# A change to a kernel

A Trainium2 kernel in raw Bass. Each change is traced through the code before it is run; then its result is given, and at the end why.

## The inputs

From the reference program:

~~~python
D_MODEL = 1024
BATCH = 1
SEQ = 256
DEPTH = 1
HG_HEADS = 4
HG_DK = 128
HG_DV = 128
HG_KEY_WIDTH = HG_HEADS * HG_DK
HG_WIDTH = HG_HEADS * HG_DV
HG_CHUNK = 64
MB_HEADS = 8
MB_DH = 64
MB_WIDTH = MB_HEADS * MB_DH
MB_BLOCK = 256
MB_TOPK = 3
MB_QCHUNK = 16
REL_BUCKETS = 32
REL_MAX_DIST = 128
N_GROUPS = 4
EXPERTS_PER_GROUP = 8
N_EXPERTS = N_GROUPS * EXPERTS_PER_GROUP
TOP_K = 2
EXPERT_HIDDEN = 512
MOE_BLOCK = 128
DN_ALPHA = (2.0 * DEPTH) ** 0.25
DN_BETA = (8.0 * DEPTH) ** -0.25
NORM_EPS = 1e-5
IN_SIZES = (HG_KEY_WIDTH, HG_KEY_WIDTH, HG_WIDTH, HG_WIDTH, MB_WIDTH, MB_WIDTH, MB_WIDTH, D_MODEL, D_MODEL)
IN_COLS = sum(IN_SIZES)
DEPTH_2 = 2
FOX_HEADS = 8
FOX_HEAD_DIM = 64
DIFF_HEADS = 4
DIFF_HEAD_DIM = 64
DIFF_V_DIM = 2 * DIFF_HEAD_DIM
FOX_WIDTH = FOX_HEADS * FOX_HEAD_DIM
DIFF_WIDTH = DIFF_HEADS * DIFF_V_DIM
MIX_WIDTH = FOX_WIDTH + DIFF_WIDTH
D_FF = 2816
Q_BLOCK = 128
ROPE_THETA = 10000.0
FFN_RES_WEIGHT = 0.5
IN_COLS_2 = int(sum(IN_SPLITS))
def setup_inputs(seed=0):
    out = dict(first_inputs(seed))
    for name, value in second_inputs(seed + 1).items():
        if name != "x":
            out[name + "_2"] = value
    return out
def setup_inputs(seed=0):
    import zlib
    import numpy as np
    out = dict(_drawn_inputs(seed))
    spreads = {}
    factors = {'lb_logits': 3.875,
     'hg_norm_g': 2.798,
     'rel_bias': 3.114,
     'b_group': 4.058,
     'b_expert': 4.35,
     'ffn1_norm_2': 4.287,
     'lambda_q1_2': 4.528,
     'diff_subln_2': 17.005,
     'ffn2_norm_2': 5.815,
     'final_norm_2': 7.493,
     'mix_norm_2': 2.973,
     'lambda_q2_2': 3.714,
     'lambda_k2_2': 3.305}
    for name, (base, spread) in spreads.items():
        noise = np.random.default_rng([zlib.crc32(name.encode()), seed]).standard_normal(out[name].shape)
        drawn = base * np.exp(spread * noise) if base else spread * noise
        out[name] = __import__('jax').numpy.asarray(drawn.astype(out[name].dtype))
    for name, factor in factors.items():
        out[name] = (out[name] * factor).astype(out[name].dtype)
    return out
~~~

## The kernel

This version passes the check below. Parts that the changes do not touch are left out, as marked.

~~~python
import math
from contextlib import ExitStack
import numpy as np
import concourse.bass as bass
from concourse import mybir
# ... lines 6 to 11 stand in the diff
P = 128
T = 256
TT = T // P
D = 1024
KB = D // P
HG_HEADS = 4
SUB = 16
NSUB = T // SUB
MB_HEADS = 8
DH = 64
BUCKETS = 32
MAX_DIST = 128
GROUPS = 4
PER_GROUP = 8
EXPERTS = GROUPS * PER_GROUP
# ... lines 27 to 34 left out
NEG = -1e30
PER_SLOT = 24
SLOT = PER_SLOT * P
# ... lines 38 to 44 left out
T_BLOCKS = 36
# ... lines 46 to 49 left out
EXPERT_PAIRS = EXPERT_SLOTS // 2
WIN = 32
# ... lines 52 to 66 left out
WINDOWS = T // WIN
# ... lines 68 to 70 left out
FIRST_UNITS = 22
LAYER_UNITS = len(MIX_ORDER)
# ... lines 73 to 79 stand in the diff
          "rel": 8, "final": 8, "layers": LAYERS * 29}
LAYER_PARAMS = {"ffn1": 8, "mix": 8, "ffn2": 8, "subln": 1, "lam": 4}
ROWS = {"b_router": ROUTED}
def offsets(widths):
    at, out = 0, {}
# ... lines 85 to 88 left out
PAIRS = KB // 2
# ... lines 90 to 93 left out
def projection_units():
    blocks = [("t", i) for i in range(0, T_BLOCKS, 2)]
# ... lines 96 to 108 left out
EXPERT_SETS = 3
ROUNDS = EXPERTS // EXPERT_SETS
# ... lines 111 to 116 stand in the diff
FIRST_H = KB + PAIRS + 2 + KB
class Chain:
# ... lines 119 to 124 left out
    def mark(self, instruction):
        instruction.then_inc(self.sem, 1)
        self.n += 1
    def wait(self):
        self.eng.wait_ge(self.sem, self.n)
# ... lines 130 to 134 left out
def program(nc, x_in, first_w, moe_w, layer_w, consts_in, late_in, iota_in, params_in, rows_in, b_v_in, out):
    ctx = ExitStack()
    with ctx:
        def sb(name, shape, dt=F32):
            return ctx.enter_context(nc.sbuf_tensor(name, shape, dt))
        def overlaid(name, shape, before, parts, after):
            with nc.sbuf_tensor(name, shape, F32) as first:
# ... lines 142 to 149 left out
        def S(name):
            if name not in sems:
                sems[name] = ctx.enter_context(nc.semaphore(name))
            return sems[name]
        c_at, c_n = offsets(CONSTS)
        late_at, late_n = offsets(LATE)
        p_at, p_n = offsets(PARAMS)
# ... lines 157 to 159 left out
        params = sb("params", [P, p_n])
# ... lines 161 to 163 left out
        x_t = sb("x_t", [P, KB, T])
        h_t = sb("h_t", [P, KB, T])
        sq = sb("sq", [P, KB, T])
        stat = sb("stat", [P, 4, T])
        vtok, hid_vtok = overlaid("vtok", [P, TT, D], 0, {"hid_vtok": (4, 2, T)}, 0)
# ... lines 169 to 174 stand in the diff
        negb = negb_tile[:, 0:4]
        norm_cols = sb("norm_cols", [P, 4 * KB + 2])
# ... lines 177 to 182 left out
        r_tok = sb("r_tok", [P, TT])
        mean_tok = sb("mean_tok", [P, 2 * TT + 1])
        negmean, negmean_scaled, eps_col = mean_tok[:, 0:TT], mean_tok[:, TT:2 * TT], mean_tok[:, 2 * TT:]
# ... lines 186 to 208 left out
        mq, mk, grow, bias = one["mq"], one["mk"], one["grow"], one["bias"]
# ... lines 210 to 216 left out
        AREA_SLOTS = EXPERT_SLOTS * SLOT
        iota, picked = area[:, AREA_SLOTS:AREA_SLOTS + WINDOWS * P], area[:, AREA_SLOTS + WINDOWS * P:AREA_SLOTS + 10 * P]\
            .rearrange("p (s n) -> p s n", s=2)
        after_sums = sq[:, :, :].rearrange("p k t -> p (k t)")
        share, picked_t, y = (after_sums[:, i * T:(i + 1) * T].rearrange("p (s n) -> p s n", s=2) for i in range(3))
# ... lines 222 to 230 left out
        routing = probs[:, 0:2, :, :].rearrange("p r a t -> p (r a t)")
        counts_t = probs[0:EXPERTS, 2, :, :].rearrange("p a t -> p (a t)")
        passes_of, more_of = counts_t[:, 0:1], counts_t[:, 8:8 + WINDOWS]
# ... lines 234 to 245 left out
        bank = ctx.enter_context(nc.psum_tensor("bank", [P, 8, 512], F32))
        ps = [bank[:, i, :] for i in range(8)]
# ... lines 248 to 283 left out
        def const(name, parts=P):
            at, n = c_at[name]
            return consts[0:parts, at:at + n]
# ... lines 287 to 289 left out
        def param(name, i, n=1, parts=P):
            at = p_at[name][0] + i
            return params[0:parts, at:at + n]
# ... lines 293 to 320 left out
        def wide_before(value):
            return PAIRS * (2 if value > 2 else value - 1) + PAIRS * sum(v % 3 == 1 for v in range(4, value))
# ... lines 323 to 374 left out
        def settled(eng):
            eng.sem_inc(S("waits_passed"), 1)
# ... lines 377 to 388 left out
        ones, ident = const("ones"), const("ident")
# ... lines 390 to 497 left out
        def _(pool):
# ... lines 499 to 537 left out
            def scaled(layer, f):
                for c in range(CHUNKS):
# ... lines 540 to 542 left out
                    pool.tensor_tensor(up, up, stat[:, 3, :], ALU.mult).then_inc(S("up_scaled"), 1)
# ... lines 544 to 548 left out
            pool.tensor_tensor(sq[:, 0, :], sq[:, 0, :], sq[:, 1, :], ALU.add).then_inc(S("folded"), 1)
            pool.wait_ge(S("wide_done"), PAIRS)
# ... lines 551 to 558 stand in the diff
                by = stat[:, 2:3, :].to_broadcast([P, 2, T])
                own.mark(pool.tensor_tensor(x_t[:, pair, :], x_t[:, pair, :], by, ALU.mult))
            own.wait()
            for p in range(PAIRS):
                pair = slice(2 * p, 2 * p + 2)
                shift = stat[:, 1:2, :].to_broadcast([P, 2, T])
                own.mark(pool.tensor_tensor(x_t[:, pair, :], x_t[:, pair, :], shift, ALU.add))
            own.wait()
# ... lines 567 to 572 stand in the diff
            for layer in range(LAYERS):
                if layer:
# ... lines 575 to 582 left out
        def _(pe):
            def half(bank, i, parts=P):
                return ps[bank][0:parts, i * T:(i + 1) * T]
            def spread_factor(bank, n):
                pe.wait_ge(S("factor_ready"), n + 1)
                for j in range(TT):
                    m = pe.matmul(ps[bank][:, T + j * P:T + (j + 1) * P], r_tok[:, j:j + 1].to_broadcast([P, P]), ident,
# ... lines 590 to 605 stand in the diff
                    for k in (4 + 2 * i, 5 + 2 * i):
                        for j in range(TT):
                            last = pe.matmul(ps[1][:, j:j + 1], h_t[:, k, j * P:(j + 1) * P], ones[:, 0:1],
                                             start=i == j == 0 and k == 4, stop=k == KB - 1, skip_group_check=True)
                last.then_inc(S("sum_ready"), 1)
                def weighted_squares(blocks):
                    for k in blocks:
                        pe.matmul(half(4, 0), gain_squared[:, k:k + 1].to_broadcast([P, P]), sq[:, k, :],
# ... lines 614 to 619 stand in the diff
                for _ in range(n):
                    pe.matmul(half(bank, 0), ident, consts[:, 0:T], start=True, stop=True)
# ... lines 622 to 625 left out
            def score(n):
# ... lines 627 to 630 left out
                for j in range(TT):
                    for unit in range(2):
                        rows_of = slice(DH * unit, DH * (unit + 1))
                        last = pe.matmul(ps[2 + unit][:, SEEN[j]], mq[rows_of, n, j * P:(j + 1) * P],
                                         mk[rows_of, n, 0:(j + 1) * P], start=True, stop=True)
                last.then_inc(S("score_done"), 1)
            def turn(n):
# ... lines 638 to 640 left out
                for unit in range(2):
                    for i in range(3):
                        last = pe.transpose(ps[6 + unit][:, i * P:(i + 1) * P],
                                            seen[:, 2 * (n % 2) + unit, i * P:(i + 1) * P], ident)
                last.then_inc(S("turned"), 1)
            def values(n):
# ... lines 647 to 652 left out
                for i in range(TT):
                    for unit in range(2):
                        at = 512 + (2 * n + unit) * DH
                        last = pe.matmul(ps[5][DH * unit:DH * (unit + 1), i * P:T], vtok[:, i, at:at + DH],
# ... lines 657 to 659 left out
            def diagonal(d):
                pe.wait_ge(S("band_p_ready"), d + 1)
                for h in range(HG_HEADS):
                    last = pe.matmul(ps[4][WIN * h:WIN * (h + 1), 0:T], const("one_row")[:, WIN - 1 - d:2 * WIN - 1 - d],
# ... lines 664 to 848 left out
            for j in range(2, KB):
# ... lines 850 to 853 left out
                for k in range(KB):
                    last = out_block(j, k)
# ... lines 856 to 879 left out
            squares_summed(KB - 1).then_inc(S("sum_ready"), 2)
            logits_of(KB - 2)
            logits_of(KB - 1).then_inc(S("logits_done"), 1)
            for j in range(TT):
                for k in range(KB):
                    last = pe.transpose(ps[4 + 2 * j + k // 4][:, k % 4 * P:(k % 4 + 1) * P],
                                        x_t[:, k, j * P:(j + 1) * P], ident)
            last.then_inc(S("x_tok_done"), 1)
# ... lines 888 to 894 left out
            def combine(start, told=None):
                for side in range(2):
                    for g in range(GROUP):
                        rows_of = slice(WIN * g, WIN * (g + 1))
                        m = pe.matmul(half(4 + g, side), y[rows_of, side, :], share_t[rows_of, :],
# ... lines 900 to 910 stand in the diff
            pe.matmul(ps[3][:, EXPERTS:2 * EXPERTS], ones, assigned[:, 0, :], start=True, stop=False)
            pe.matmul(ps[3][:, EXPERTS:2 * EXPERTS], strict, assigned[:, 1, :], start=False, stop=True)
# ... lines 913 to 923 stand in the diff
                    if at % SLOT < D:
                        pe.wait_ge(S("last_slot_full"), 16)
                elif at % (2 * SLOT) < D:
                    singles = 16 if m // 2 == 0 and not (isinstance(turn, int) and turn == 0) else 0
# ... lines 928 to 933 stand in the diff
                settled(pe)
                for j in range(TT):
                    for g in range(GROUP):
                        m = pe.matmul(ps[2][WIN * g:WIN * (g + 1), 0:T], pick[:, j, :],
# ... lines 938 to 956 stand in the diff
                        m = pe.matmul(ps[0][WIN * g:WIN * (g + 1), 0:T], tokens, weights[:, T * g:T * (g + 1)],
                                      start=k == 0, stop=k == KB - 1)
# ... lines 959 to 965 left out
                    pe.reg_mov(passes_end, pe.value_load(meta[0:1, 0:1], min_val=1, max_val=WINDOWS))
# ... lines 967 to 972 stand in the diff
                pe.wait_ge(S("hid_ready"), nth)
                settled(pe)
                pe.transpose(ps[1][:, 0:P], two["hid"], ident).then_inc(S("hid_turned"), 1)
                pe.wait_ge(S("hid_t_ready"), nth)
                settled(pe)
                for k in range(4):
                    weights = expert_weights(held, (KB + k) * D, rounds, last)
                    tokens = two["hid_t"][:, k * WIN:(k + 1) * WIN]
# ... lines 981 to 986 left out
            def expert(turn, held, last=False):
                packed = pe.value_load(meta[0:1, bass.ds(EXPERT_SETS * turn + held, 1)], min_val=1,
                                       max_val=16 * (EXPERTS + ASSIGNED // WIN) + WINDOWS)
                before, passes = packed // 16, packed % 16
                with pe.Fori(0, passes) as w:
                    expert_pass(before + w + 1, turn, held, last)
# ... lines 993 to 995 left out
            for held in range(1, EXPERT_SETS):
                expert(0, held)
# ... lines 998 to 1006 stand in the diff
                pe.wait_ge(S("sq_summed"), value - 1)
                pe.matmul(half(norm_bank(value), 0), ones, sq[:, 0, :], start=True, stop=True).then_inc(S("sum_ready"), 1)
# ... lines 1009 to 1013 left out
            def last_sums(p):
# ... lines 1015 to 1021 left out
                if p == PAIRS - 1:
                    m.then_inc(S("sum_ready"), 1)
# ... lines 1024 to 1249 left out
        def _(act):
# ... lines 1251 to 1254 left out
            def squares(waited, value):
                for p in range(PAIRS):
                    act.wait_ge(S(waited), PAIRS * (value - 1) + p + 1)
                    settled(act)
                    pair = slice(2 * p, 2 * p + 2)
                    act.activation(sq[:, pair, :], x_t[:, pair, :], ACT.Square).then_inc(S("sq_ready"), 1)
# ... lines 1261 to 1421 left out
            split_hi(21)
            act.activation(lbs[:, 1:2], lbs[:, 4:5], ACT.Sqrt)
# ... lines 1424 to 1448 stand in the diff
                settled(act)
                act.copy(picked, ps[2][:, 0:T].rearrange("p (s n) -> p s n", s=2)).then_inc(S("picked_ready"), 1)
                act.wait_ge(S("up_done"), nth)
# ... lines 1452 to 1456 left out
                act.wait_ge(S("share_turned"), nth)
                settled(act)
# ... lines 1459 to 1465 stand in the diff
                before, passes = packed // 16, packed % 16
                with act.Fori(0, passes) as w:
                    expert_pass(before + w + 1)
# ... lines 1469 to 1475 stand in the diff
                if q >= LAYERS * LAYER_SLOTS:
                    return
# ... lines 1478 to 1481 left out
                act.copy(hi_of(q)[:, cols], ring[:, PLACES[q % len(PLACES)], cols]).then_inc(S("hi_a_ready"), 1)
            def hi_b(q):
                if has_b(q) and q < LAYERS * LAYER_SLOTS:
                    cols = b_part(q)
                    act.copy(hi_of(q)[:, cols], ring[:, PLACES[q % len(PLACES)], cols]).then_inc(S("hi_b_ready"), 1)
# ... lines 1487 to 1492 left out
            def square(p):
                pair = slice(2 * p, 2 * p + 2)
                act.activation(sq[:, pair, :], x_t[:, pair, :], ACT.Square).then_inc(S("sq_ready"), 1)
            def pair_hi(value, p):
                act.wait_ge(S("x_updates"), PAIRS * (1 + value) + p + 1)
# ... lines 1498 to 1501 left out
            def mixed_tokens_hi(value, q_before):
                for p in range(PAIRS):
                    act.wait_ge(S("x_updates"), PAIRS * (1 + value) + p + 1)
# ... lines 1505 to 1671 left out
                    hi_a(q)
                    hi_b(q)
# ... lines 1674 to 1680 stand in the diff
                act.activation(h_hi[:, k, :], h_t[:, k, :], ACT.Identity, bias=first_bias[:, k:k + 1])\
                    .then_inc(S("h_hi_ready"), 1)
# ... lines 1683 to 1689 left out
        def _(dve):
            own = Chain(dve, S("dve_own"))
            tt, ts, stt = dve.tensor_tensor, dve.tensor_scalar, dve.scalar_tensor_tensor
            def over(a, n, where=1):
                v = a.unsqueeze(where)
                return v.to_broadcast([*v.shape[:where], n, *v.shape[where + 1:]])
            def scores_in(n):
# ... lines 1697 to 1701 left out
                for unit in range(2):
                    for j in range(TT):
                        m = dve.tensor_tensor_reduce(out=seen[:, first + unit, SEEN[j]], in0=ps[2 + unit][:, SEEN[j]],
                                                     in1=bias[:, 2 * n + unit, P * (1 - j):T], scale=1.0,
                                                     scalar=-3e38, op0=ALU.add, op1=ALU.max,
                                                     accum_out=small[:, first + unit, 0, j:j + 1])
# ... lines 1708 to 1776 left out
            def tokens_lo(value, k):
                dve.wait_ge(S("h_hi_ready"), FIRST_H + KB * (value - 1) + k + 1)
                if value == 1:
                    stt(h_lo[:, k, :], h_t[:, k, :], first_bias[:, k:k + 1], h_hi[:, k, :].bitcast(F32),
                        ALU.add, ALU.subtract).then_inc(S("h_ready"), 1)
                    return
                stt(h_lo[:, k, :], x_t[:, k, :], norm_gain(value, k), h_hi[:, k, :].bitcast(F32),
                    ALU.mult, ALU.subtract).then_inc(S("h_ready"), 1)
# ... lines 1785 to 1793 left out
            def lo_b(q):
                if has_b(q) and q < LAYERS * LAYER_SLOTS:
                    cols = b_part(q)
                    dve.wait_ge(S("hi_b_ready"), b_parts(q))
                    tt(lo_of(q)[:, cols], ring[:, PLACES[q % len(PLACES)], cols], hi_of(q)[:, cols].bitcast(F32),
                       ALU.subtract).then_inc(S("lo_b_ready"), 1)
# ... lines 1800 to 1805 left out
            def factor_of_tokens(bank, sums, n):
                dve.wait_ge(S("sum_ready"), sums)
                ts(r_tok[:], ps[bank][:, 0:TT], 1.0 / D, EPS, ALU.mult, ALU.add).then_inc(S("var_ready"), 1)
                dve.wait_ge(S("std_ready"), n + 1)
                dve.reciprocal(r_tok[:], r_tok[:]).then_inc(S("factor_ready"), 1)
                dve.wait_ge(S("factor_spread"), min(n, 3) + 1)
            def half_of(bank):
                return ps[bank][:, 0:T]
# ... lines 1814 to 1823 stand in the diff
                    tt(h_t[:, 4 + 2 * i:6 + 2 * i, :], a, b, ALU.add).then_inc(S("folded"), 1)
                lo_a(0, slice(D, PART_A * P))
                dve.wait_ge(S("sum_ready"), 4)
                ts(r_tok[:], ps[1][:, 0:TT], 1.0 / D, EPS, ALU.mult, ALU.add).then_inc(S("var_ready"), 1)
                dve.wait_ge(S("std_ready"), 3)
                dve.reciprocal(r_tok[:], r_tok[:]).then_inc(S("factor_ready"), 1)
# ... lines 1830 to 1840 left out
            def first_factor():
                dve.wait_ge(S("sum_ready"), 5)
# ... lines 1843 to 1845 left out
                tt(stat[:, 1, :], stat[:, 1, :], stat[:, 2, :], ALU.mult).then_inc(S("var_ready"), 1)
# ... lines 1847 to 1849 left out
            def residual_scaled(p):
                pair = x_t[:, 2 * p:2 * p + 2, :]
                tt(pair, pair, over(stat[:, 2, :], 2), ALU.mult).then_inc(S("scaled"), 1)
            dve.wait_ge(S("x_loaded"), 16)
            for k in range(KB):
# ... lines 1855 to 1857 left out
                tt(wide_lo(k), x_t[:, k, :], wide_hi(k).bitcast(F32), ALU.subtract).then_inc(S("h_ready"), 1)
# ... lines 1859 to 2079 left out
            own(ts(negmean, total, -1.0 / D, None, ALU.mult))
            own(tt(r_tok[:], total, negmean, ALU.mult))
            tt(r_tok[:], r_tok[:], ps[1][:, 0:TT], ALU.add).then_inc(S("var_ready"), 1)
# ... lines 2083 to 2094 stand in the diff
                own(tt(key, values, over(best, values.shape[2], 2), ALU.is_equal))
                own(tt(key, key, over(rev, TT), ALU.mult))
                own(dve.tensor_reduce(rank, key, AX.X, ALU.max))
                own(tt(where, key, over(rank, values.shape[2], 2), ALU.is_equal))
# ... lines 2099 to 2102 left out
            own.wait()
            for j in range(TT):
                own.mark(stt(logits[:, j, :], logits[:, j, :], r_tok[:, j:j + 1], router_bias, ALU.mult, ALU.add))
            tt(negmean_scaled, negmean, r_tok[:], ALU.mult).then_inc(S("factor_ready"), 1)
# ... lines 2107 to 2152 stand in the diff
                tt(two["hid"], two["sg"], ps[0][:, P:2 * P], ALU.mult).then_inc(S("hid_ready"), 1)
# ... lines 2154 to 2176 stand in the diff
            def expert(e):
                packed = dve.value_load(meta[0:1, bass.ds(e, 1)], min_val=1,
                                        max_val=16 * (EXPERTS + ASSIGNED // WIN) + WINDOWS)
                before, passes_r = packed // 16, packed % 16
                with dve.Fori(0, passes_r) as w:
                    first = nc.s_assert_within(w * P, 0, (WINDOWS - 1) * P,
                                               skip_runtime_bounds_check_because="an expert has at most T tokens")
# ... lines 2184 to 2193 stand in the diff
                for i in range(2):
                    m = tt(lams[0:DH, i:i + 1], gain(layer, "lam", 2 * i)[0:DH], gain(layer, "lam", 2 * i + 1)[0:DH],
# ... lines 2196 to 2198 left out
            def swiglu(layer, f):
# ... lines 2200 to 2208 left out
                for c in range(CHUNKS):
# ... lines 2210 to 2215 left out
                    tt(sg, sg, stat[:, 3, :], ALU.mult).then_inc(S("gate_scaled"), 1)
# ... lines 2217 to 2227 left out
                    tt(hid_lo, hid, hid_hi.bitcast(F32), ALU.subtract).then_inc(S("hid_made"), 1)
                for j in range(KB):
                    p = j // 2
                    if not at and j == 1:
                        dve.wait_ge(S("x_updates"), 3 * PAIRS)
# ... lines 2233 to 2417 left out
            own.wait()
            dve.wait_ge(S("gain_applied"), PAIRS - 1)
            for p in range(PAIRS):
                pair = h_t[:, 2 * p:2 * p + 2, :]
                tt(pair, pair, over(ps[0][:, T:2 * T], 2), ALU.mult).then_inc(S("h_made"), 1)
def constant_tables():
    idx = np.arange(P)
    t = np.arange(T)
    bucket = np.arange(T, dtype=np.int64)
    half = BUCKETS // 2
# ... lines 2428 to 2430 left out
    bucket = np.where(bucket < half, bucket, np.minimum(log_part, BUCKETS - 1))
# ... lines 2432 to 2435 left out
    tables = {
        "ident": np.eye(P), "ones": np.ones((P, P)), "tri": idx[:, None] <= idx[None, :],
# ... lines 2438 to 2445 stand in the diff
        "lam_init": np.tile(np.array([[v, 1.0 - v] for v in init]).reshape(1, -1), (P, 1)),
    }
# ... lines 2448 to 2453 left out
    iota = np.tile((1 + WIN * np.arange(WINDOWS)[:, None, None] + np.arange(WIN)[None, None, :]
# ... lines 2455 to 2462 left out
def slots(a, n):
    full = np.zeros((P, n * SLOT), np.float32)
# ... lines 2465 to 2475 left out
def layouts(i):
    w, b = i["w_in"][0], i["b_in"][0]
    at = {}
    first = 0
    for name, n in (("q", 512), ("f", 512), ("v", 512), ("g", 512), ("mq", 512), ("mk", 512), ("mv", 512),
                    ("ga", 1024), ("gb", 1024)):
        at[name] = slice(first, first + n)
        first += n
    early, later = ("q", "f", "g"), ("mq", "mk", "ga", "gb")
    blocks = slots(flat(*[sub_blocks(w[:, at[n]]) for n in ("q", "f", "mq", "mk", "g", "ga", "gb")]), T_BLOCKS // 3)
# ... lines 2486 to 2495 left out
        both = flat(up, down).reshape(P, EXPERT_PAIRS, 2 * SLOT)
# ... lines 2497 to 2500 left out
        for first, name in ((0, "ffn1"), (FFN2_AT, "ffn2")):
# ... lines 2502 to 2507 left out
        w2 = i["w_in_2"][n]
# ... lines 2509 to 2532 left out
    params = np.concatenate([
        b_in, columns(i["lb_logits"][0]), columns(i["lb_logits"][1]), columns(i["hg_norm_g"][0]),
        columns(i["ln1_g"][0]), columns(i["ln1_b"][0]), columns(i["ln2_g"][0]), columns(i["ln2_b"][0]),
        rel, columns(i["final_norm_2"]), *per_layer], axis=1)
# ... lines 2537 to 2539 left out
    consts, late, iota = constant_tables()
# ... lines 2541 to 2555 left out
~~~

## The check

Each version is built for the chip and then run in the instruction-level simulator with its race detector on. The run must end, and the outputs must be finite and agree with the reference within bounds. A version can fail by a data race, a semaphore race, a deadlock, NaN or inf, wrong values, a read of memory that it has not written, or a refusal by the build. The simulator fills memory that was never written with NaN and refuses most reads of bytes that still belong to an earlier tile.

## Change 1, to the kernel above

~~~diff
--- before.py
+++ after.py
@@ -6,6 +6,7 @@
 F32 = mybir.dt.float32
 F32R = mybir.dt.float32r
 I32 = mybir.dt.int32
+U32 = mybir.dt.uint32
 ALU = mybir.AluOpType
 ACT = mybir.ActivationFunctionType
 AX = mybir.AxisListType
@@ -73,7 +74,7 @@
 LOCAL = T
 SEEN = (slice(0, P), slice(P, 3 * P))
 CONSTS = {"ident": P, "ones": P, "tri": P, "tri_strict": P, "band": SUB * SUB,
-          "blk": P // SUB, "one_row": 2 * WIN - 1, "rev_group": GROUPS, "rev_expert": EXPERTS, "bucket": T,
+          "blk": P // SUB, "one_row": 2 * WIN - 1, "rev_group": GROUPS, "fold": P, "expert": EXPERTS, "bucket": T,
           "lam_init": 2 * LAYERS, "full": WINDOWS, "pack": EXPERTS}
 LATE = {"cos": T, "sin": T, "causal": 3 * P, "fbias": LAYERS * 8}
 PARAMS = {"b_in": T_BLOCKS, "lb": 8, "hg_g": 4, "ln1_g": 8, "ln1_b": 8, "ln2_g": 8, "ln2_b": 8,
@@ -111,6 +112,7 @@
 LAST_EXPERTS = EXPERTS % EXPERT_SETS
 FIRST_FULL = [len(range(i, FIRST_SLOTS, FIRST_RAW)) if i < FIRST_RAW else 1 for i in range(len(PLACES))]
 THIRDS = 3
+BEST = 8
 FIRST_UNREAD = 8
 THIRD = SLOT // THIRDS
 FIRST_SPLIT = FIRST_SLOTS + 2 * (THIRDS - 1)
@@ -169,6 +171,7 @@
         probs, hid_probs = overlaid("probs", [P, 4, TT, T], 0, {"hid_probs": (4, 2, T)}, 0)
         probs_t, hid_probs_t = overlaid("probs_t", [P, 2, TT, T], 0, {"hid_probs_t": (2, 2, T)}, 0)
         small = sb("small", [P, 4, 4, TT])
+        y_sum = sb("y_sum", [P, 1])[:, :]
         meta = sb("meta", [1, 2 * EXPERTS], I32)
         lbs = sb("lbs", [P, 24])
         negb_tile = sb("negb", [P, 12])
@@ -551,8 +554,20 @@
             pool.dma_start(iota, iota_in).then_inc(S("iota_loaded"), 16)
             pool.wait_ge(S("sum_ready"), 2)
             pool.memset(y, 0.0)
+            pool.memset(y_sum, 0.0)
             pool.memset(share_t, 0.0).then_inc(S("combine_zero"), 1)
-            pool.wait_ge(S("spread_copied"), 1)
+            def table(at, n):
+                return routing[:, at:at + TT * n].rearrange("p (j n) -> p j n", j=TT)
+            e1, e2, second_share, shares = table(192, EXPERTS), table(256, EXPERTS), table(384, EXPERTS), \
+                table(832, EXPERTS)
+            pgrp, den, w1, w2, second = (routing[:, a:a + TT] for a in (614, 620, 622, 624, 960))
+            pool.wait_ge(S("den_made"), 1)
+            own(pool.tensor_tensor(w1, pgrp, den, ALU.mult))
+            own.mark(pool.tensor_tensor(shares, e1, w1.unsqueeze(2).to_broadcast([P, TT, EXPERTS]), ALU.mult))
+            own(pool.tensor_tensor(w2, w1, second, ALU.mult))
+            own(pool.tensor_tensor(second_share, e2, w2.unsqueeze(2).to_broadcast([P, TT, EXPERTS]), ALU.mult))
+            pool.tensor_tensor(shares, shares, second_share, ALU.add).then_inc(S("shares_made"), 1)
+            pool.wait_ge(S("norm_copied"), 2)
             pool.wait_ge(S("select_ready"), 1)
             for p in range(PAIRS):
                 pair = slice(2 * p, 2 * p + 2)
@@ -567,6 +582,12 @@
             for k in range(KB):
                 m = pool.tensor_scalar(x_t[:, k, :], x_t[:, k, :], param("ln1_g", k), param("ln1_b", k),
                                        ALU.mult, ALU.add)
+            m.then_inc(S("x_by_pool"), 1)
+            pool.wait_ge(S("norm_copied"), 3)
+            for p in range(PAIRS):
+                pair = slice(2 * p, 2 * p + 2)
+                mean = stat[:, 1:2, :].to_broadcast([P, 2, T])
+                m = pool.tensor_tensor(x_t[:, pair, :], x_t[:, pair, :], mean, ALU.add)
             m.then_inc(S("x_by_pool"), 1)
             pool.wait_ge(S("x_updates"), 2 * PAIRS)
             pool.dma_start(three["late"], late_in).then_inc(S("late_loaded"), 16)
@@ -590,16 +611,12 @@
                                   start=True, stop=True)
                 m.then_inc(S("factor_spread"), 1)
             def second_norm_sums():
-                for p in range(PAIRS):
-                    pe.wait_ge(S("x_updates"), PAIRS + p + 1)
-                    for k in (2 * p, 2 * p + 1):
-                        last = pe.matmul(half(0, 0), ones, x_t[:, k, :], start=k == 0, stop=k == KB - 1)
-                last.then_inc(S("sum_ready"), 1)
-                for p in range(PAIRS):
-                    pe.wait_ge(S("centred"), p + 1)
-                    for k in (2 * p, 2 * p + 1):
+                def weighted_sum(blocks):
+                    for k in blocks:
                         pe.matmul(half(5, 0), gain_bias[:, k:k + 1].to_broadcast([P, P]), x_t[:, k, :],
                                   start=k == 0, stop=k == KB - 1)
+                pe.wait_ge(S("x_updates"), 2 * PAIRS)
+                weighted_sum(range(KB - 2))
                 keep_clock(1)
                 for i in range(2):
                     pe.wait_ge(S("folded"), 2 + i)
@@ -614,6 +631,7 @@
                                   start=k == 0, stop=k == KB - 1)
                 weighted_squares(range(2))
                 spread_factor(1, 2)
+                weighted_sum(range(KB - 2, KB))
                 weighted_squares(range(2, KB))
                 pe.matmul(ps[6][:, 0:1], ones, bias_sum, start=True, stop=True).then_inc(S("sum_ready"), 1)
             def keep_clock(n, bank=3):
@@ -900,11 +918,8 @@
                                       start=start and side == 0, stop=True, skip_group_check=True)
                         if told and side:
                             m.then_inc(S(told), 1)
-            pe.wait_ge(S("x_tok_ready"), 1)
-            pe.wait_ge(S("combine_zero"), 1)
-            combine(True)
             keep_clock(2, 0)
-            pe.wait_ge(S("assigned_ready"), 1)
+            pe.wait_ge(S("routing_ready"), 1)
             assigned = routing[:, 0:TT * EXPERTS].rearrange("p (j e) -> p j e", j=TT)
             strict = const("tri_strict")
             pe.matmul(ps[3][:, 0:EXPERTS], strict, assigned[:, 0, :], start=True, stop=True)
@@ -913,11 +928,13 @@
             pe.matmul(ps[3][0:EXPERTS, P:P + 1], assigned[:, 0, :], ones[:, 0:1], start=True, stop=False)
             pe.matmul(ps[3][0:EXPERTS, P:P + 1], assigned[:, 1, :], ones[:, 0:1], start=False, stop=True)\
                 .then_inc(S("counts_done"), 1)
-            keep_clock(1, 0)
-            pe.wait_ge(S("counts_ready"), 1)
+            pe.wait_ge(S("norm_copied"), 1)
+            pe.wait_ge(S("combine_zero"), 1)
+            combine(True)
+            pe.wait_ge(S("routing_ready"), 2)
             pe.matmul(ps[0][0:1, 320:320 + EXPERTS], passes_of[:, 0:1], const("pack", EXPERTS), start=True, stop=True)
             pe.matmul(ps[0][0:1, 352:352 + EXPERTS], passes_of[:, 0:1], strict[0:EXPERTS, 0:EXPERTS],
-                      start=True, stop=True).then_inc(S("starts_done"), 1)
+                      start=True, stop=True).then_inc(S("counts_done"), 1)
             def expert_weights(held, at, turn, last):
                 m = EXPERT_SLOTS * held + at // SLOT
                 if last and at // SLOT == EXPERT_SLOTS - 1:
@@ -928,6 +945,9 @@
                     pe.wait_ge(pair_full[m // 2], 32 + singles + 16 * turn)
                     settled(pe)
                 return moe_slot(m)[:, at % SLOT:at % SLOT + D]
+            def expert_means():
+                return pe.matmul(ps[3][:, T:T + 1], const("fold"), y_sum,
+                                 start=True, stop=True)
             def expert_pass(nth, turn, held, last):
                 pe.wait_ge(S("share_t_ready"), nth)
                 pe.wait_ge(S("select_ready"), nth)
@@ -938,19 +958,23 @@
                                       x_tok[:, j, T * g:T * (g + 1)], start=j == 0, stop=j == TT - 1)
                 m.then_inc(S("picked_done"), 1)
                 if turn is FIRST_PASS:
-                    pe.wait_ge(S("spread_copied"), 1)
-                    keep_clock(2, 1)
+                    pe.wait_ge(S("norm_copied"), 2)
+                    keep_clock(1, 1)
                 pe.wait_ge(S("picked_ready"), nth)
                 settled(pe)
                 for side in range(2):
                     m = pe.transpose(ps[1][:, P * (1 + side):P * (2 + side)], picked[:, side, :], ident)
                 m.then_inc(S("picked_turned"), 1)
+                pe.wait_ge(S("y_summed"), nth)
+                settled(pe)
+                expert_means().then_inc(S("y_mean_done"), 1)
                 if turn is FIRST_PASS:
-                    keep_clock(3, 0)
-                pe.wait_ge(S("picked_t_ready"), nth)
-                settled(pe)
+                    keep_clock(1, 0)
                 rounds = 0 if turn is FIRST_PASS else turn
                 for k in range(KB):
+                    if k % 4 == 0:
+                        pe.wait_ge(S("picked_t_ready" if k else "picked_front_ready"), nth)
+                        settled(pe)
                     weights = expert_weights(held, k * D, rounds, last)
                     tokens = picked_t[:, k % 2, k // 2 * WIN:(k // 2 + 1) * WIN]
                     for g in range(GROUP):
@@ -967,6 +991,8 @@
                 pe.wait_ge(S("y_ready"), nth)
                 settled(pe)
                 combine(False)
+                pe.wait_ge(S("share_ready"), nth)
+                settled(pe)
                 for j in range(TT):
                     m = pe.transpose(ps[2][:, T + j * P:T + (j + 1) * P], share[:, j, :], ident)
                 m.then_inc(S("share_turned"), 1)
@@ -998,9 +1024,16 @@
             with pe.Fori(1, ROUNDS) as turn:
                 for held in range(EXPERT_SETS):
                     expert(turn, held)
+            pe.wait_ge(S("x_by_pool"), 1)
+            for k in range(KB):
+                m = pe.matmul(half(0, 1), ones, x_t[:, k, :], start=k == 0, stop=k == KB - 1)
+            m.then_inc(S("sum_ready"), 1)
+            pe.wait_ge(S("norm_copied"), 3)
             for held in range(LAST_EXPERTS):
                 expert(ROUNDS, held, held == LAST_EXPERTS - 1)
             pe.wait_ge(S("moe_done"), 1)
+            expert_means().then_inc(S("last_mean_done"), 1)
+            pe.wait_ge(S("moe_done"), 2)
             combine(False, "wide_done")
             second_norm_sums()
             def norm_sum(value):
@@ -1424,25 +1457,28 @@
             squares("x_updates", 1)
             act.wait_ge(S("var_ready"), 2)
             act.activation(r_tok[:], r_tok[:], ACT.Sqrt, bias=eps_col, scale=1.0 / D).then_inc(S("std_ready"), 1)
+            act.activation(lbs[:, 1:2], lbs[:, 4:5], ACT.Exp)
             act.wait_ge(S("factor_ready"), 2)
             act.wait_ge(S("x_tok_done"), 1)
-            for j in range(TT):
-                for i in range(2):
-                    m = act.activation(vtok[:, j, i * 512:(i + 1) * 512], ps[4 + 2 * j + i][:, :], ACT.Identity,
-                                       bias=negmean_scaled[:, j:j + 1], scale=r_tok[:, j:j + 1])
-            m.then_inc(S("x_tok_ready"), 1)
-            act.wait_ge(S("group_shifted"), 1)
+            act.wait_ge(S("shifted"), 1)
             shifted = routing[:, 896:896 + TT * GROUPS]
-            act.activation(shifted, shifted, ACT.Exp).then_inc(S("group_exp"), 1)
-            act.wait_ge(S("second_shifted"), 1)
+            act.activation(shifted, shifted, ACT.Exp).then_inc(S("exp_made"), 1)
+            def token_part(j, i):
+                return act.activation(vtok[:, j, i * 512:(i + 1) * 512], ps[4 + 2 * j + i][:, :], ACT.Identity,
+                                      bias=negmean_scaled[:, j:j + 1], scale=r_tok[:, j:j + 1])
+            token_part(0, 0)
+            token_part(0, 1)
+            token_part(1, 0)
+            act.wait_ge(S("shifted"), 2)
             second = routing[:, 960:960 + TT]
-            act.activation(second, second, ACT.Exp).then_inc(S("second_exp"), 1)
+            act.activation(second, second, ACT.Exp).then_inc(S("exp_made"), 1)
+            token_part(1, 1).then_inc(S("norm_copied"), 1)
             act.wait_ge(S("factor_spread"), 2)
-            act.copy(stat[:, 1:3, :], ps[1].rearrange("p (i t) -> p i t", i=2)).then_inc(S("spread_copied"), 1)
-            act.wait_ge(S("starts_done"), 1)
+            act.copy(stat[:, 1:3, :], ps[1].rearrange("p (i t) -> p i t", i=2)).then_inc(S("norm_copied"), 1)
+            act.wait_ge(S("counts_done"), 2)
             act.copy(meta[0:1, :], ps[0][0:1, 320:320 + 2 * EXPERTS]).then_inc(S("meta_ready"), 1)
             act.activation(lbs[:, 1:2], lbs[:, 4:5], ACT.Silu)
-            act.sem_inc(S("y_ready"), 1)
+            act.sem_inc(S("y_summed"), 1)
             act.sem_inc(S("share_t_ready"), 1)
             def expert_pass(nth, passes_end=None):
                 act.wait_ge(S("picked_done"), nth)
@@ -1459,7 +1495,8 @@
                 act.copy(share_t, ps[2][:, T:2 * T]).then_inc(S("share_t_ready"), 1)
                 act.wait_ge(S("down_done"), nth)
                 settled(act)
-                act.copy(y, ps[3][:, 0:T].rearrange("p (s n) -> p s n", s=2)).then_inc(S("y_ready"), 1)
+                act.activation(y, ps[3][:, 0:T].rearrange("p (s n) -> p s n", s=2), ACT.Copy, accum_out=y_sum)\
+                    .then_inc(S("y_summed"), 1)
             def expert(e):
                 packed = act.value_load(meta[0:1, bass.ds(e, 1)], min_val=1,
                                         max_val=16 * (EXPERTS + ASSIGNED // WIN) + WINDOWS)
@@ -1469,7 +1506,11 @@
             passes_end = act.alloc_register("first_passes")
             with act.Fori(0, passes_end) as w:
                 expert_pass(w + 1, passes_end)
-            with act.Fori(1, EXPERTS) as e:
+            with act.Fori(1, EXPERTS - LAST_EXPERTS) as e:
+                expert(e)
+            act.wait_ge(S("sum_ready"), 3)
+            act.activation(stat[:, 1, :], ps[0][:, T:2 * T], ACT.Copy, scale=-1.0 / D).then_inc(S("norm_copied"), 1)
+            with act.Fori(EXPERTS - LAST_EXPERTS, EXPERTS) as e:
                 expert(e)
             act.copy(lbs[:, 0:1], lbs[:, 4:5]).then_inc(S("moe_done"), 1)
             def hi_a(q):
@@ -1674,7 +1715,8 @@
             hi_a(0)
             hi_a(1)
             table_for_root()
-            squares("centred", 1)
+            act.wait_ge(S("wide_done"), wide_before(2) + PAIRS)
+            squares("x_updates", 2)
             root("var_ready", 3, r_tok[:], r_tok[:], "std_ready")
             for k in range(KB):
                 act.wait_ge(S("scaled"), k + 1)
@@ -1814,10 +1856,6 @@
             def second_norm():
                 dve.wait_ge(S("x_updates"), 2 * PAIRS)
                 lo_a(0, slice(0, D))
-                dve.wait_ge(S("sum_ready"), 3)
-                for p in range(PAIRS):
-                    pair = x_t[:, 2 * p:2 * p + 2, :]
-                    stt(pair, over(ps[0][:, 0:T], 2), -1.0 / D, pair, ALU.mult, ALU.add).then_inc(S("centred"), 1)
                 for i in range(2):
                     dve.wait_ge(S("sq_ready"), PAIRS + 2 * i + 2)
                     a, b = sq[:, 4 * i:4 * i + 2, :], sq[:, 4 * i + 2:4 * i + 4, :]
@@ -2083,12 +2121,14 @@
             def table(at, n):
                 return routing[:, at:at + TT * n].rearrange("p (j n) -> p j n", j=TT)
             logits, e1, e2 = table(64, ROUTED), table(192, EXPERTS), table(256, EXPERTS)
-            masked, keyed, rank_of = table(320, EXPERTS), table(384, EXPERTS), table(448, EXPERTS)
+            masked, rank_of = table(320, EXPERTS), table(448, EXPERTS)
             shares = table(832, EXPERTS)
             chosen, keyed_g, shifted = table(512, GROUPS), table(544, GROUPS), table(896, GROUPS)
             penalty = table(576, GROUPS)
             gmax, rank, gsum, pgrp = (routing[:, a:a + TT] for a in (608, 610, 612, 614))
-            top1, top2, den, w1, w2 = (routing[:, a:a + TT] for a in (616, 618, 620, 622, 624))
+            den = routing[:, 620:622]
+            best = routing[:, 640:640 + TT * BEST].rearrange("p (j n) -> p j n", j=TT)
+            best_at = routing[:, 672:672 + TT * BEST].bitcast(U32).rearrange("p (j n) -> p j n", j=TT)
             second = routing[:, 960:960 + TT]
             assigned = table(0, EXPERTS)
             def first_of(values, best, rev, key, where):
@@ -2107,46 +2147,54 @@
             own.wait()
             lg = logits[:, :, 0:GROUPS]
             own(dve.tensor_reduce(gmax, lg, AX.X, ALU.max))
-            tt(shifted, lg, over(gmax, GROUPS, 2), ALU.subtract).then_inc(S("group_shifted"), 1)
+            tt(shifted, lg, over(gmax, GROUPS, 2), ALU.subtract).then_inc(S("shifted"), 1)
             first_of(lg, gmax, const("rev_group"), keyed_g, chosen)
             own(ts(penalty, chosen, -2.0 * NEG, NEG, ALU.mult, ALU.add))
             le = logits[:, :, GROUPS:].rearrange("p j (g e) -> p j g e", g=GROUPS)
             me = masked.rearrange("p j (g e) -> p j g e", g=GROUPS)
             own(tt(me, le, over(penalty, PER_GROUP, 3), ALU.min))
-            own(dve.tensor_reduce(top1, masked, AX.X, ALU.max))
-            first_of(masked, top1, const("rev_expert"), keyed, e1)
-            own(stt(masked, e1, 3.0 * NEG, masked, ALU.mult, ALU.add))
-            own(dve.tensor_reduce(top2, masked, AX.X, ALU.max))
-            tt(second, top2, top1, ALU.subtract).then_inc(S("second_shifted"), 1)
-            first_of(masked, top2, const("rev_expert"), keyed, e2)
-            tt(assigned, e1, e2, ALU.add).then_inc(S("assigned_ready"), 1)
-            dve.wait_ge(S("group_exp"), 1)
+            for j in range(TT):
+                own.mark(dve.max(best[:, j, :], masked[:, j, :]))
+            own.wait()
+            for j in range(TT):
+                own.mark(dve.max_index(best_at[:, j, :], best[:, j, :], masked[:, j, :]))
+            tt(second, best[:, :, 1], best[:, :, 0], ALU.subtract).then_inc(S("shifted"), 1)
+            own.wait()
+            for choice, where in enumerate((e1, e2)):
+                own.mark(tt(where, over(const("expert"), TT), over(best_at[:, :, choice], EXPERTS, 2), ALU.is_equal))
+            own.wait()
+            tt(assigned, e1, e2, ALU.add).then_inc(S("routing_ready"), 1)
+            dve.wait_ge(S("exp_made"), 1)
             own(dve.tensor_reduce(gsum, shifted, AX.X, ALU.add))
             own(dve.reciprocal(pgrp, gsum))
-            dve.wait_ge(S("second_exp"), 1)
-            own(ts(den, second, 1.0, None, ALU.add))
-            own(dve.reciprocal(den, den))
-            own(tt(w1, pgrp, den, ALU.mult))
-            own(tt(w2, w1, second, ALU.mult))
+            dve.wait_ge(S("exp_made"), 2)
+            own(ts(den, second, 1.0, -float(D), ALU.add, ALU.mult))
+            dve.reciprocal(den, den).then_inc(S("den_made"), 1)
             def selected(e, first):
                 for j in range(TT):
                     m = ts(pick[:, j, :], iota[:, bass.ds(first, WIN)], rank_of[:, j, bass.ds(e, 1)], None, ALU.is_equal)
                 m.then_inc(S("select_ready"), 1)
             def shared(e, first):
                 for j in range(TT):
-                    ts(share[:, j, :], iota[:, bass.ds(first, P)], rank_of[:, j, bass.ds(e, 1)],
-                       shares[:, j, bass.ds(e, 1)], ALU.is_equal, ALU.mult)
+                    m = ts(share[:, j, :], iota[:, bass.ds(first, P)], rank_of[:, j, bass.ds(e, 1)],
+                           shares[:, j, bass.ds(e, 1)], ALU.is_equal, ALU.mult)
+                m.then_inc(S("share_ready"), 1)
             def picked_moved(nth):
                 dve.wait_ge(S("picked_turned"), nth)
                 settled(dve)
-                gains, biases = (params[:, p_at[name][0]:p_at[name][0] + KB].rearrange("p (g s) -> p s g", s=2)
-                                 for name in ("ln1_g", "ln1_b"))
-                tokens = picked_t.rearrange("p s (g n) -> p s g n", n=WIN)
-                tt(tokens, ps[1][:, P:3 * P].rearrange("p (s g n) -> p s g n", s=2, n=WIN), over(gains, WIN, 3),
-                   ALU.mult).then_inc(S("picked_scaled"), 1)
-                dve.wait_ge(S("picked_scaled"), nth)
+                for k in range(KB):
+                    at = k % 2 * P + k // 2 * WIN
+                    m = ts(picked_t[:, k % 2, k // 2 * WIN:(k // 2 + 1) * WIN], ps[1][:, P + at:P + at + WIN],
+                           param("ln1_g", k), param("ln1_b", k), ALU.mult, ALU.add)
+                    if k % 4 == 3:
+                        m.then_inc(S("picked_t_ready" if k == KB - 1 else "picked_front_ready"), 1)
+            def y_centred():
+                return ts(y, ps[3][:, 0:T].rearrange("p (s n) -> p s n", s=2), -float(D), ps[3][:, T:T + 1],
+                          ALU.mult, ALU.add)
+            def previous_centred(nth):
+                dve.wait_ge(S("y_mean_done"), nth)
                 settled(dve)
-                tt(tokens, tokens, over(biases, WIN, 3), ALU.add).then_inc(S("picked_t_ready"), 1)
+                y_centred().then_inc(S("y_ready"), 1)
             def hidden(nth):
                 dve.wait_ge(S("moe_silu"), nth)
                 settled(dve)
@@ -2154,23 +2202,21 @@
                 dve.wait_ge(S("hid_turned"), nth)
                 settled(dve)
                 dve.tensor_copy(two["hid_t"], ps[1][:, 0:P]).then_inc(S("hid_t_ready"), 1)
-            own.mark(tt(shares, e1, over(w1, EXPERTS, 2), ALU.mult))
-            own(tt(keyed, e2, over(w2, EXPERTS, 2), ALU.mult))
-            own.mark(tt(shares, shares, keyed, ALU.add))
             dve.wait_ge(S("counts_done"), 1)
-            own(ts(more_of, const("full", EXPERTS), ps[3][0:EXPERTS, P:P + 1], None, ALU.is_lt))
-            dve.tensor_reduce(passes_of, more_of, AX.X, ALU.add).then_inc(S("counts_ready"), 1)
             own.mark(stt(rank_of, ps[3][:, 0:TT * EXPERTS].rearrange("p (j n) -> p j n", j=TT), 1.0, assigned,
                          ALU.add, ALU.mult))
-            own.wait()
+            own(ts(more_of, const("full", EXPERTS), ps[3][0:EXPERTS, P:P + 1], None, ALU.is_lt))
+            dve.tensor_reduce(passes_of, more_of, AX.X, ALU.add).then_inc(S("routing_ready"), 1)
             dve.wait_ge(S("iota_loaded"), 16)
             passes_end = dve.alloc_register("first_passes")
             with dve.Fori(0, passes_end) as w:
                 first = nc.s_assert_within(w * P, 0, (WINDOWS - 1) * P,
                                            skip_runtime_bounds_check_because="an expert has at most T tokens")
                 selected(0, first)
+                picked_moved(w + 1)
+                previous_centred(w + 1)
+                dve.wait_ge(S("shares_made"), 1)
                 shared(0, first)
-                picked_moved(w + 1)
                 dve.wait_ge(S("meta_ready"), 1)
                 dve.reg_mov(passes_end, dve.value_load(meta[0:1, 0:1], min_val=1, max_val=WINDOWS))
                 hidden(w + 1)
@@ -2184,10 +2230,13 @@
                     selected(e, first)
                     shared(e, first)
                     picked_moved(before + w + 1)
+                    previous_centred(before + w + 1)
                     hidden(before + w + 1)
             with dve.Fori(1, EXPERTS) as e:
                 expert(e)
-            dve.wait_ge(S("x_by_pool"), 1)
+            dve.wait_ge(S("last_mean_done"), 1)
+            y_centred().then_inc(S("moe_done"), 1)
+            dve.wait_ge(S("x_by_pool"), 2)
             residual(2, ALPHA, 1.0)
             second_norm()
             def layer_constants(layer):
@@ -2438,8 +2487,9 @@
         "tri_strict": idx[:, None] < idx[None, :], "band": band.reshape(P, -1),
         "blk": (idx // SUB)[:, None] == np.arange(P // SUB)[None, :],
         "one_row": np.tile(np.arange(2 * WIN - 1) == WIN - 1, (P, 1)),
+        "fold": (idx % WIN)[:, None] == (idx % WIN)[None, :],
         "rev_group": np.tile(np.arange(GROUPS, 0, -1), (P, 1)),
-        "rev_expert": np.tile(np.arange(EXPERTS, 0, -1), (P, 1)),
+        "expert": np.tile(np.arange(EXPERTS), (P, 1)),
         "bucket": np.concatenate([by_distance, np.zeros((P - BUCKETS, T))]),
         "full": np.tile(np.append(-1.0, WIN * np.arange(1, WINDOWS) + 0.5), (P, 1)),
         "pack": np.pad(16.0 * (idx[:EXPERTS, None] < idx[None, :EXPERTS]) + np.eye(EXPERTS), ((0, P - EXPERTS), (0, 0))),
~~~

### Trace

1. Hunks in order.
- `U32`, `BEST = 8`; `CONSTS` swaps `rev_expert` (32 columns) for `fold` (128) and `expert` (32).
- New `y_sum` [128,1].
- Pool: `y_sum` memset; `shares` products on `den_made`, `shares_made`; later `x_t` plus `stat[:, 1]` on `norm_copied` 3, second `x_by_pool`.
- PE: no mean pass in `second_norm_sums`; `combine(True)` moved after the counts; `expert_means` into `ps[3][:, T]`; `share_ready`; column sums of `x_t` into `half(0, 1)`; two `moe_done` levels.
- Act: split token copies, merged semaphores, `accum_out=y_sum`, mean copy between experts 29 and 30.
- DVE: `max`/`max_index` top-two; `den` scaled by -D; per-block `picked_moved`; `y_centred`.
- Tables `fold`, `expert`.

2. Constants. Could the dictionary orders misplace a column? Already before the change `lam_init` sits before `full` and `pack` in `CONSTS` and after them in `tables`, with different widths, so packing goes by name. Growth is 512 bytes plus a padded column per partition; no total can be formed.

3. Routing range. `best` is 640:656, `best_at` 672:688, `den` 620:622, `second_share` 384:448, `shares` 832:896, `rank_of` 448:512, `shifted` 896:904, `second` 960:962. None overlap within 1024 columns. `masked` has -1e30 outside the chosen group, which has eight members, so the eight maxima come from that group. `own.wait()` stands between `max` and `max_index`, and again before `is_equal` reads `best_at`. The uint32 stream is converted to fp32 on VectorE, as the Trainium skill says, and indices below 32 are exact. The last `own.wait()` precedes `assigned`.

4. Pool's products. Are all inputs finished? `pgrp` was closed by `own`, `second` by `exp_made` 2, which DVE waited on, `e1`/`e2` by `own.wait()`, and `den` carries `den_made`. On Pool `own.mark(shares)` is covered by the following `own(w2)`, and `own(second_share)` precedes the sum. DVE's first `shared` stands behind `dve.wait_ge(S("shares_made"), 1)`. Sign: `den` becomes -1/(D(1+second)), hence both shares carry -1/D.

5. Merged semaphores. `shifted`, `routing_ready` come from DVE alone; `exp_made`, `norm_copied` from Act; `counts_done` from PE. `sum_ready` is 2 after `squares_summed(...).then_inc(..., 2)`, then 3 for the new column sums, 4 for the folded sums, 5 for `bias_sum`; waits of 3, 4 and 5 agree. `moe_done` has two writers. Could DVE's increment meet the wait for 1? DVE waits on `last_mean_done`, which PE issues after that wait, so it cannot.

6. Start of routing on PE. `combine(True)` writes banks 4 to 7, which Act reads in four `token_part`s. The increment to `norm_copied` 1 is on the last, and Act is strict FIFO. `combine_zero` orders the three Pool memsets; they run on the same partitions and the increment is on the last. `keep_clock(2, 0)` lost the preceding `x_tok_ready` wait; lines 888 to 894 before it are left out. The printed reads that may still be open there are of bank 1 and banks 4 to 7; Act's read of bank 0, the `meta` copy, comes later. The starts product follows `routing_ready` 2, and Act copies `meta` after `counts_done` 2.

7. First expert pass. PE has `share_t_ready` 1 from Act's `sem_inc` and `select_ready` 1; it picks, waits `norm_copied` 2 and writes bank 1, which Act has finished copying. After `picked_ready` 1 it transposes. `y_summed` 1 comes from `sem_inc`; `y_sum` is zero. `expert_means` writes `ps[3][:, T:T+1]`. Do DVE's `rank_of` and `more_of` still read bank 3? PE waited `routing_ready` 2, whose `passes_of` follows `own(ts(more_of...))`, so both are done.

8. Does `y_centred` read unwritten PSUM in this pass? `ps[3][:, 0:T]` holds results of earlier matmuls: `score` already wrote `ps[2 + unit][:, SEEN[j]]`, columns 0 to 383 over 128 rows, and the counts overlaid part. These are finite. `combine(False)` then multiplies by `share_t`, still zero from the memset, so the contribution is zero and no NaN arises.

9. Progress in pass 1. DVE: `selected`, `picked_moved` after `picked_turned`, `previous_centred` after `y_mean_done`, `shared`, `meta_ready`, `hidden`. PE: front blocks after `picked_front_ready`, the rest after `picked_t_ready`, then `y_ready` 1, `share_ready` 1, transposes. Act: `up_done`, `share_turned`, `down_done`. No wait closes a cycle. `keep_clock(1, 0)` touches bank 0 after Act's `meta` copy, since `picked_ready` comes later on Act.

10. Pass 2 and a middle pass n. Act's write of `y` and `y_sum` follows `down_done` n-1, and `y_summed` reaches n. PE then writes column T; DVE reads bank 3 after `y_mean_done` n, and PE's next down products stand after `y_ready` n. Act's raw `y` and DVE's centred `y` are ordered through PE. `share` of pass n overwrites that of n-1 after `hid_turned` n-1, which PE issues after the share transposes. The bank is never used by two engines at once.

11. Arithmetic. A `y` row holds 256 values of one group's token; `fold` adds the four rows with equal index mod 32. The result is -D*y + sum, times -share/D, that is share*(y - mean). `picked_moved` uses k = 2g + s, matching the removed `(g s)` rearrangement. Legality: `activation` with `accum_out` is an engine facility; the printed call gives a [P,1] destination for a [P,2,128] output. The builder's shape handling is not printed.

12. Experts 30 and 31. `ROUNDS` = 10, `LAST_EXPERTS` = 2. PE finishes 30 experts, Act runs the first pass plus e = 1..29, also 30. PE sums `x_t` after `x_by_pool` 1 into bank 0; the earlier hidden reads there ended with `hid_ready`. Act writes `stat[:, 1]`, whose Pool readers had ended with `own.wait()`. PE holds expert 30 until `norm_copied` 3. Pool subtracts and signals `x_by_pool` 2, for which DVE waits before `residual(2, ...)`.

13. Second norm. Removing the mean from both summands leaves the linear residual centred. Could Act's squares overwrite `y` in `sq` while PE combines? `wide_done` must reach `wide_before(2) + PAIRS` = 8, the end of that combine. The late `weighted_sum(range(KB - 2, KB))` reads `x_t`; `residual_scaled` uses `stat[:, 2]` and is called after `first_factor`, which waits `sum_ready` 5, behind those products. Lines 1830 to 1840 are left out. Group 5 starts once at k = 0 and its bank is not restarted between.

14. No fault was found. The riskiest access is DVE's read of bank 3 in `y_centred` before any expert product exists; the zero memset of `share_t` and the earlier matmul writes close it, and `pe.wait_ge(S("y_ready"), nth)` closes the bank conflict. Remaining doubt lies in the accumulator operand and unprinted lines. The forecast is a pass.

Verdict before the run: it passes the check (chance of passing: 77 in 100).

### Result

The version passed the check.

## Why change 1 passed

A near version failed with a data race:

~~~text
PsumBankConflict: PSUM bank conflict (core 0): PE WRITE(bank) and the earlier DVE READ(bank) both use PSUM bank 5, partitions 0-31, and nothing orders them: the earlier instruction is DVE instruction #743 and engine PE is only synchronized with DVE instructions through #742.
[cut]
~~~

From that version to this one:

~~~diff
--- before.py
+++ after.py
@@ -612,9 +612,10 @@
                 m.then_inc(S("factor_spread"), 1)
             def second_norm_sums():
-                for p in range(PAIRS):
-                    pe.wait_ge(S("x_updates"), PAIRS + p + 1)
-                    for k in (2 * p, 2 * p + 1):
+                def weighted_sum(blocks):
+                    for k in blocks:
                         pe.matmul(half(5, 0), gain_bias[:, k:k + 1].to_broadcast([P, P]), x_t[:, k, :],
                                   start=k == 0, stop=k == KB - 1)
+                pe.wait_ge(S("x_updates"), 2 * PAIRS)
+                weighted_sum(range(KB - 2))
                 keep_clock(1)
                 for i in range(2):
@@ -631,4 +632,5 @@
                 weighted_squares(range(2))
                 spread_factor(1, 2)
+                weighted_sum(range(KB - 2, KB))
                 weighted_squares(range(2, KB))
                 pe.matmul(ps[6][:, 0:1], ones, bias_sum, start=True, stop=True).then_inc(S("sum_ready"), 1)
~~~

The change most easily breaks in `second_norm_sums`, at PE's first write of PSUM bank 5. `combine` leaves the expert sums in `half(4 + g, side)`, banks 4 to 7, and DVE's `residual(2, ALPHA, 1.0)` takes them in, four pairs of blocks, one `x_updates` step each. `weighted_sum` then reuses bank 5 through `half(5, 0)`. It stays right because `pe.wait_ge(S("x_updates"), 2 * PAIRS)`, value 8, stands before the first such matmul, so all four pairs are done.

The near version waited per pair: `pe.wait_ge(S("x_updates"), PAIRS + p + 1)`. At p = 0 that is 5, which covers only pair 0, and PE at once wrote bank 5, where pair 1's sums lie. The message fits: PE's write conflicts with DVE #743 on bank 5, while PE is synchronized only through #742. Likely #742 is pair 0's update and #743 is pair 1's; the body of `residual` is not printed.

The rule comes from the message and from the Trainium skill's page on PSUM: two engines on one bank and quadrant must be ordered by bank, whatever the columns. By that page the near version's overlap would raise `PSUM_COLLISION` on a chip (not run).

The trace in hindsight. The forecast was right. Step 13 came nearest to the decisive place but did not close it: it checked the squares, the reads of `x_t` and that the bank "is not restarted between", and never asked who read bank 5 before k = 0. The closing wait for 8 goes unquoted, and step 14 names bank 3 as the riskiest access instead. Recounts hold: `wide_before(2) + PAIRS` is 4 + 4 = 8, 32 experts give 10 rounds and 2 left over, and `score` covers columns 0 to 383. Steps 6 and 13 leaned partly on left-out lines. The result settles the doubt of step 11 over `accum_out=y_sum` with a [P,2,128] output, as far as build and simulator go; a chip was not run.

To carry over. When a matmul group that reuses a PSUM bank is moved earlier or loses a wait, list the engine that last read that bank and check that the wait before the first write covers that read, not merely the SBUF operand the matmul takes in.
